# A change to a kernel

A Trainium2 kernel in Tile. Each change is traced through the code before it is run; then its result is given, and at the end why.

## The inputs

From the reference program:

~~~python
D_MODEL = 1024
BATCH = 1
SEQ = 256
DEPTH = 1
N_HEADS = 8
HEAD_DIM = 64
ATTN_WIDTH = N_HEADS * HEAD_DIM
MOBA_BLOCK = 256
MOBA_TOPK = 3
Q_CHUNK = 64
ROPE_THETA = 500000.0
ROT_DIM = HEAD_DIM // 4
CONV_GROUPS = 8
CONV_WIDTH = 512
CONV_K = 3
D_FF = 2816
FFN_CONV_K = 3
GATE_WIDTH = 2 * D_MODEL
IN_WIDTH = 3 * ATTN_WIDTH + 3 * CONV_WIDTH + GATE_WIDTH
DEEPNORM_ALPHA = (2.0 * DEPTH) ** 0.25
DEEPNORM_BETA = (8.0 * DEPTH) ** -0.25
LN_EPS = 1e-5
kernel_name = "hybrid_moba_shortconv_convffn_deepnorm"
_drawn_inputs = setup_inputs
def setup_inputs(seed: int = 0) -> dict:
    key = jax.random.key(seed)
    ks = jax.random.split(key, 16)
    f32 = jnp.float32
    nrm = lambda k, shape, s: jax.random.normal(k, shape, f32) * s
    return {
        "x": jax.random.normal(ks[0], (BATCH, SEQ, D_MODEL), f32),
        "positions": jnp.broadcast_to(jnp.arange(SEQ, dtype=jnp.int32), (BATCH, SEQ)),
        "w_in": nrm(ks[1], (DEPTH, D_MODEL, IN_WIDTH), D_MODEL ** -0.5),
        "b_gate": nrm(ks[2], (DEPTH, GATE_WIDTH), 0.1),
        "w_attn_out": nrm(ks[3], (DEPTH, ATTN_WIDTH, D_MODEL), ATTN_WIDTH ** -0.5),
        "conv_w_mix": nrm(ks[4], (DEPTH, CONV_K, CONV_WIDTH), CONV_K ** -0.5),
        "w_conv_out": nrm(ks[5], (DEPTH, CONV_WIDTH, D_MODEL), CONV_WIDTH ** -0.5),
        "w_o": nrm(ks[6], (DEPTH, D_MODEL, D_MODEL), DEEPNORM_BETA * D_MODEL ** -0.5),
        "ln1_g": 1.0 + nrm(ks[7], (DEPTH, D_MODEL), 0.02),
        "ln1_b": nrm(ks[8], (DEPTH, D_MODEL), 0.02),
        "w_up": nrm(ks[9], (DEPTH, D_MODEL, 2 * D_FF), D_MODEL ** -0.5),
        "conv_w_ffn": nrm(ks[10], (DEPTH, FFN_CONV_K, 2 * D_FF), FFN_CONV_K ** -0.5),
        "w_down": nrm(ks[11], (DEPTH, D_FF, D_MODEL), DEEPNORM_BETA * D_FF ** -0.5),
        "ln2_g": 1.0 + nrm(ks[12], (DEPTH, D_MODEL), 0.02),
        "ln2_b": nrm(ks[13], (DEPTH, D_MODEL), 0.02),
    }
def setup_inputs(seed=0):
    import zlib
    import numpy as np
    out = dict(_drawn_inputs(seed))
    spreads = {}
    factors = {'b_gate': 5.188, 'ln1_g': 2.749, 'ln1_b': 2.867, 'ln2_g': 2.891, 'ln2_b': 2.747}
    for name, (base, spread) in spreads.items():
        noise = np.random.default_rng([zlib.crc32(name.encode()), seed]).standard_normal(out[name].shape)
        drawn = base * np.exp(spread * noise) if base else spread * noise
        out[name] = __import__('jax').numpy.asarray(drawn.astype(out[name].dtype))
    for name, factor in factors.items():
        out[name] = (out[name] * factor).astype(out[name].dtype)
    return out
~~~

## The kernel

This version passes the check below. Parts that the changes do not touch are left out, as marked.

~~~python
import math
from contextlib import ExitStack
import concourse.bass as bass
import concourse.tile as tile
from concourse import mybir
from concourse._compat import with_exitstack
F32 = mybir.dt.float32
F32R = mybir.dt.float32r
BF16 = mybir.dt.bfloat16
I32 = mybir.dt.int32
U16 = mybir.dt.uint16
AF = mybir.ActivationFunctionType
ALU = mybir.AluOpType
P = 128
S = 256
D = 1024
KT = D // P
H = 8
HD = 64
AW = 512
CW = 512
DFF = 2816
NP = DFF // P
ALPHA = 2.0 ** 0.25
EPS = 1e-5
SCALE = 1.0 / math.sqrt(HD)
NEG = -1e30
INV_FREQ = [1.0, 0.1939227432012558, 0.03760603070259094, 0.007292664609849453,
            0.0014142135623842478, 0.00027424818836152554, 5.318295734468848e-05,
            1.0313385246263351e-05]
TWO_PI = 6.283185307179586
PI_LO = 3.1415925
MAGIC = 12582912.0
def two_pi_parts(n, bits):
    parts, rest = [], TWO_PI
    for _ in range(n):
        e = math.floor(math.log2(rest))
        q = 2.0 ** (e - bits + 1)
        c = math.floor(rest / q) * q
        parts.append(c)
        rest -= c
    parts.append(rest)
    return parts
CHUNK = 2048
PIECES = {0: (0, 512, 1280, 1792), 1: (0, 768, 1792)}
OFF_B, OFF_C, OFF_H, OFF_G = 3 * AW, 3 * AW + CW, 3 * AW + 2 * CW, 3 * AW + 3 * CW
TAIL = 8
LAST = 4
# ... lines 49 to 55 stand in the diff
        c, off = len(chunks), 0
        chunks.append([])
        for k, n, blocks in us:
            chunks[c].append(len(units))
            units.append((c, off, k, n, blocks))
            off += k * n
        assert off <= CHUNK
    def mark(name):
        first[name] = len(units)
    def halves(w, c0):
        for half in range(2):
            chunk(*[(2, 512, [(w, k, k + 1, c0, c0 + 512) for k in (4 * half + 2 * u, 4 * half + 2 * u + 1)])
# ... lines 68 to 73 stand in the diff
              (2, 512, [("w_in", k, k + 1, 0, 1024)]),
              (1, 512, [("w_in", k, k + 1, 1024, 1536)]))
    for off in (OFF_H, OFF_C, OFF_B):
        mark(off)
        halves("w_in", off)
    for cb in GATE_BLOCKS:
        mark(("g", cb))
        halves("w_in", OFF_G + cb * 512)
    for nh in range(2):
        for nm in ("co", "ao"):
            mark((nm, nh))
            chunk(*[(2, 512, [(nm, 2 * u, 2 * u + 2, nh * 512, nh * 512 + 512)]) for u in range(2)])
    mark("wo")
    for k in range(0, 8, 2):
# ... lines 88 to 97 stand in the diff
    for d in range((NP - TAIL) // 2, NP // 2):
        if ("dn", d) not in first:
            mark(("dn", d))
            rows("w_dn", 2 * d)
    return chunks, units, first
def transfers(chunks, units):
    out, at = [], 0
    for c, us in enumerate(chunks):
        end = units[us[-1]][1] + units[us[-1]][2] * units[us[-1]][3]
        cuts = PIECES.get(c, (0, end))
        assert cuts[-1] == end
        out.append([])
        for a, b in zip(cuts, cuts[1:]):
            out[c].append((a, b, at))
            at += P * (b - a)
    return out
@with_exitstack
def layer_kernel(ctx: ExitStack, tc: tile.TileContext, x, wpack, cpack, b_gate, ln1_g, ln1_b, ln2_g, ln2_b, out):
    nc = tc.nc
    cst = ctx.enter_context(tc.tile_pool(name="cst", bufs=1))
    big = ctx.enter_context(tc.tile_pool(name="big", bufs=1))
    wp = ctx.enter_context(tc.tile_pool(name="wp", bufs=1))
    tmp = ctx.enter_context(tc.tile_pool(name="tmp", bufs=1))
    psum = ctx.enter_context(tc.tile_pool(name="psum", bufs=4, space=bass.MemoryType.PSUM))
    single = ExitStack()
    ps_pool = single.enter_context(tc.tile_pool(name="qk", bufs=2, space=bass.MemoryType.PSUM))
    ctx.enter_context(tc.manual_schedule())
    def acc_bank(name):
        return psum.tile([P, 512], F32, tag="acc", name=name)
    def ps_bank(name):
        return ps_pool.tile([P, 512], F32, tag="ps", name=name)
    def scratch(shape, name, bufs=None, tag="scr"):
        return tmp.tile(shape, F32, tag=tag, name=name, bufs=bufs or 6)
    halves = None
    xr = None
    RAW_BUFS, HL_BUFS = 3, 9
    RAW_HOMES = {3: "d8", 4: "e8", 5: "rows", 6: "x"}
    EARLY = RAW_BUFS + len(RAW_HOMES)
    chunks, plan_units, U = plan()
    blocks = transfers(chunks, plan_units)
    units = [dict(chunk=c, off=off, shape=(k, n), h=None, l=None) for c, off, k, n, _ in plan_units]
    raws = []
    XR_CHUNK, LN2_CHUNK = 26, 61
    ln2 = None
    def issue_dma(c):
        nonlocal xr, ln2
        while len(raws) <= c and len(raws) < len(chunks):
            i = len(raws)
            if i in RAW_HOMES:
                t = big.tile([P, CHUNK], F32, tag=RAW_HOMES[i], name=f"raw{i}")
            else:
                t = wp.tile([P, CHUNK], F32, tag="raw", name=f"raw{i}", bufs=RAW_BUFS)
            raws.append(t)
            for a, b, off in blocks[i]:
                nc.sync.dma_start(t[:, a:b], wpack[off:off + P * (b - a)].rearrange("(p n) -> p n", p=P))
            if i == XR_CHUNK:
                xr = big.tile([P, 2, D], F32, tag="x", name="xr")
                nc.sync.dma_start(xr, x[0].rearrange("(t p) d -> p t d", p=P))
            if i == LN2_CHUNK:
                ln2 = big.tile([P, 2, D], F32, tag="e8", name="ln2")
                for j, g in enumerate((ln2_g, ln2_b)):
                    nc.sync.dma_start(ln2[:, j, :], bass.AP(tensor=g.tensor, offset=g.offset, ap=[[0, P], [1, D]]))
    LAST_UNITS = [U[("dn", i // 2)] + i % 2 for i in range(NP - LAST, NP)]
# ... lines 161 to 163 left out
    def alloc(u, part, tag):
        k, n = units[u]["shape"]
        if part == "h" and u in LAST_UNITS:
            j = LAST_UNITS.index(u)
            if j < 2:
                wide["d8" if j == 0 else "xT"] = big.tile([P, 1 if j == 0 else LAST - 1, WIDE], F32R,
                                                          tag="d8" if j == 0 else "xT", name=f"wide{j}")
            wide[j] = wide["d8"][:, 0:1] if j == 0 else wide["xT"][:, j - 1:j]
            units[u][part] = wide[j][:, :, 0:n]
        else:
            units[u][part] = wp.tile([P, k, n], F32R, tag=tag, name=f"{tag}{u}", bufs=HL_BUFS)
    def split_start(u):
        issue_dma(units[u]["chunk"] + RAW_BUFS - 1)
        alloc(u, "h", "wh")
        alloc(u, "l", "wl")
        return units[u]["h"], units[u]["l"]
    def split_h(u):
        issue_dma(units[u]["chunk"] + RAW_BUFS - 1)
        alloc(u, "h", "wh")
        nc.scalar.activation(units[u]["h"], raw_of(u), AF.Copy)
    def row_sum(j):
        if j == 0:
            unread.append(scratch([P, 512], "unread"))
        nc.scalar.activation(unread[0], raw_of(LAST_UNITS[j])[:, 0, 512:D], AF.Copy, scale=-1.0 / D, accum_out=rowsum[:, j:j + 1])
# ... lines 188 to 190 left out
    def split_l(u, eng=None):
        alloc(u, "l", "wl")
        (eng or nc.vector).tensor_tensor(units[u]["l"], raw_of(u), units[u]["h"].bitcast(F32), op=ALU.subtract)
    def raw_of(u):
        un = units[u]
        k, n = un["shape"]
        return raws[un["chunk"]][:, un["off"]:un["off"] + k * n].rearrange("p (k n) -> p k n", k=k)
    def split_part(u, k0, k1, eng=None):
        un = units[u]
        hl_split(un["h"][:, k0:k1], un["l"][:, k0:k1], raw_of(u)[:, k0:k1], eng)
    def split(u, eng=None):
        if u < len(units) and units[u]["h"] is None:
            split_start(u)
            split_part(u, 0, units[u]["shape"][0], eng)
        elif u < len(units) and units[u]["l"] is None:
            split_l(u)
    def low(l, src, h):
        nc.vector.tensor_tensor(l, src, h.bitcast(F32), op=ALU.subtract)
    def hl_split(h, l, src, eng=None):
        nc.scalar.activation(h, src, AF.Copy)
        (eng or nc.vector).tensor_tensor(l, src, h.bitcast(F32), op=ALU.subtract)
    issue_dma(1)
    warm = acc_bank("warm")
    def warm_up(n):
        some = nc.const_aps.tensor(1.0, (P, P), BF16)
# ... lines 216 to 221 left out
    nc.gpsimd.affine_select(out=mask[:, 256:384], in_=mask[:, 256:384], compare_op=ALU.is_ge, fill=NEG, base=0,
                            pattern=[[-1, P]], channel_multiplier=1)
    nc.gpsimd.affine_select(out=mask[:, 0:128], in_=mask[:, 0:128], compare_op=ALU.is_ge, fill=NEG, base=0,
# ... lines 225 to 231 left out
    for i, f in enumerate(INV_FREQ):
# ... lines 233 to 236 left out
    xT = big.tile([P, KT, 2, S], F32R, tag="xT", name="xT")
# ... lines 238 to 246 left out
    def rope_tables(part):
        if part == 2:
# ... lines 249 to 251 left out
        if part == 1:
            n, r = RT["n"], RT["r"]
            for c in parts[1:]:
                nc.vector.scalar_tensor_tensor(r, n, -c, r, op0=ALU.mult, op1=ALU.add)
            nc.vector.tensor_scalar(r[:, 0], r[:, 0], math.pi / 2, None, op0=ALU.add)
# ... lines 257 to 265 left out
        for f, ph in ((0, 0.25), (1, 0.0)):
            nc.vector.tensor_scalar(n[:, f], ang, 1.0 / TWO_PI, ph, op0=ALU.mult, op1=ALU.add)
        nc.vector.tensor_scalar(n, n, MAGIC, MAGIC, op0=ALU.add, op1=ALU.subtract)
        for f in range(2):
            nc.vector.scalar_tensor_tensor(r[:, f], n[:, f], -parts[0], ang, op0=ALU.mult, op1=ALU.add)
    def mm3(o, ah, al, bh, bl, start, stop):
        nc.tensor.matmul(o, ah, bh, start=start, stop=False)
        nc.tensor.matmul(o, ah, bl, start=False, stop=False)
        nc.tensor.matmul(o, al, bh, start=False, stop=stop)
    def unit_rows(u, k0, banks, ah, al, first, last, ts=(0, 1)):
        un = units[u]
        nk = un["shape"][0]
        for t in ts:
            for k in range(nk):
                mm3(banks[t], ah[:, k0 + k, t * P:(t + 1) * P], al[:, k0 + k, t * P:(t + 1) * P],
                    un["h"][:, k, :], un["l"][:, k, :], first and k == 0, last and k == nk - 1)
    LA = 4
    QK = [ps_pool.tile([P, 2, AW], F32, tag="qk", name=f"qk{t}") for t in range(2)]
    qkH = qkHT = None
    qkT = big.tile([P, 2, 2, KT, P], F32R, tag="b16", name="qkT")
    vpt = big.tile([P, 3584], F32R, tag="c16", name="vpt")
# ... lines 287 to 289 left out
    def qk_plain(t, m):
        nonlocal qkH
        if qkH is None:
            qkH = big.tile([P, 2, 2, 2 * AW], U16, tag="rows", name="qkH")
        src = QK[t][:, m].bitcast(U16).rearrange("p (h d w) -> p w h d", d=HD, w=2)
# ... lines 295 to 314 left out
    def qk_words(e, t):
        w = QW[e, t] = scratch([P, 2, S], f"qw{e}{t}", tag="pr", bufs=2)
        src = qkHT[:, t].rearrange("p (w m g) q -> p w m (g q)", w=2, m=2)[:, :, :, e * 256:(e + 1) * 256]
# ... lines 318 to 328 left out
    SB, SM, PR = {}, {}, {}
# ... lines 330 to 351 left out
    def masked(p):
        st = tmp.tile([P, 16], F32, tag="st", name=f"st{p}", bufs=4)
# ... lines 354 to 364 left out
    def exps(p):
        sm, st = SM[p]
# ... lines 367 to 372 left out
    def normalize(p):
        pr, st = PR[p]
# ... lines 375 to 388 left out
    def probs_words(p):
        src = halves[:, 1].rearrange("p (h n) -> p h n", h=2)
# ... lines 391 to 430 left out
    done = {"h": 0, "l": 0}
    SPLIT_LAST = U[("up", 0)] + 1
    def slot(u, products=None):
# ... lines 434 to 438 left out
        ahead = AHEAD[u - C0] if 0 <= u - C0 < len(AHEAD) else (LA + 1, LA)
# ... lines 440 to 454 left out
    def evac_v():
        for t in range(2):
            h, _, b = v_parts(t)
# ... lines 458 to 467 left out
    AHEAD = list(zip(STEPS["lah"], STEPS["lal"]))
    def on(engine, step, f, *a):
        u, part = divmod(step, 2)
# ... lines 471 to 518 left out
    banks = [[QK[t][:, m] for t in range(2)] for m in range(2)] + [[acc_bank(f"v{t}") for t in range(2)]]
    def qkv_passes(k, m, ts, ps):
        wh, wl = qkv_weights(k, m)
# ... lines 522 to 528 left out
    w0, wh0, wl0 = (a[:, 0] for a in (raw_of(1), *split_start(1)))
# ... lines 530 to 572 left out
    CB = {}
    z16 = big.tile([P, 4096], U16, tag="e8", name="z16")
    b16 = big.tile([P, 4096], U16, tag="d8", name="b16")
# ... lines 576 to 582 left out
    def z_halves(t):
        dst, src = planes(z16[:, t * 1024:(t + 1) * 1024]), CB["z", t].bitcast(U16).rearrange("p (n w) -> p w n", w=2)
# ... lines 585 to 624 left out
            yT = big.tile([P, 4, 2, S], F32R, tag="e8", name="yT")
# ... lines 626 to 634 left out
    for pr in range(2):
        on(STEPS["c1E"][pr], STEPS["c1"][pr], conv1, pr)
        on(STEPS["bjE"][pr], STEPS["bj"][pr], b_words, pr)
        for e in range(2):
            on(0, STEPS["c2a"][2 * pr + e], conv2_act, pr, e)
            on(1, STEPS["c2d"][2 * pr + e], conv2_dve, pr, e)
        on(1, STEPS["c3"][pr], conv3, pr)
        on(0, STEPS["c4a"][pr], conv4_act, pr)
        on(1, STEPS["c4d"][pr], conv4_dve, pr)
    GB = {}
    gates = None
    def gate_bias(cb):
        GB["b", cb] = scratch([P, 512], f"gb{cb}", tag="gb", bufs=1)
# ... lines 648 to 650 left out
    def gate_sum(cb, t):
        nonlocal gates
        if gates is None:
            gates = big.tile([P, 2, 2 * D], F32, tag="b16", name="gates")
        nc.vector.tensor_tensor(gate_part(cb, t), GB[cb][t], GB["b", cb], op=ALU.add)
    def gate(cb, t):
        nc.scalar.activation(gate_part(cb, t), gate_part(cb, t), AF.Sigmoid)
    for i, cb in enumerate(GATE_BLOCKS):
        on(0, STEPS["gb"][i], gate_bias, cb)
# ... lines 660 to 662 left out
    for nm, off in (("h", OFF_H), ("c", OFF_C), ("b", OFF_B)):
        CB[nm] = [acc_bank(f"{nm}{t}") for t in range(2)]
        for v in range(4):
            slot(U[off] + v, lambda: unit_rows(U[off] + v, 2 * v, CB[nm], xh, xl, v == 0, v == 3))
    for cb in GATE_BLOCKS:
        GB[cb] = [acc_bank(f"g{cb}{t}") for t in range(2)]
        for v in range(4):
            slot(U[("g", cb)] + v, lambda: unit_rows(U[("g", cb)] + v, 2 * v, GB[cb], xh, xl, v == 0, v == 3))
    mT = big.tile([P, 2, KT, S], F32R, tag="c16", name="mT")
    single.close()
    pairs = ctx.enter_context(tc.tile_pool(name="pairs", bufs=2, space=bass.MemoryType.PSUM))
    def ps_pair(name):
        return pairs.tile([P, 2, 512], F32, tag="pair", name=name)
    M = {}
    mixw = big.tile([P, 2, 2048], U16, tag="rows", name="mixw")
    def mix_conv(t, nh):
        c = M["c", t, nh] = scratch([P, 512], f"mc{t}{nh}")
        nc.vector.tensor_tensor(c, M[t, nh][:, 1], gate_part(2 + nh, t), op=ALU.mult)
    def mix_pieces(t, nh):
        cuts = MIX_CUTS.get((t, nh), (0, 512))
        return list(zip(cuts, cuts[1:]))
    def mix_att(t, nh):
        a, c, y = scratch([P, 512], f"ma{t}{nh}"), M["c", t, nh], M.pop((t, nh))
        for c0, c1 in mix_pieces(t, nh):
            nc.vector.tensor_tensor(a[:, c0:c1], y[:, 0, c0:c1], gate_part(nh, t)[:, c0:c1], op=ALU.mult)
            nc.vector.tensor_tensor(c[:, c0:c1], c[:, c0:c1], a[:, c0:c1], op=ALU.add)
    def mix_halves(t, nh):
        for c0, c1 in mix_pieces(t, nh):
            src = M["c", t, nh][:, c0:c1].bitcast(U16).rearrange("p (n w) -> p w n", w=2)
            half, turned_half = (mixw[:, t, 1024 * a + 2 * c0:1024 * a + 2 * c1] for a in range(2))
            if STEPS["yhE"][2 * nh + t]:
                nc.vector.tensor_copy(planes(half), src)
            else:
                nc.scalar.activation(planes(half), src, AF.Copy)
            nc.sync.dma_start_transpose(turned_half.rearrange("p (m q) -> p m q", q=P), half)
    def mix_words(t, nh):
        for c0, c1 in mix_pieces(t, nh):
            src, dst = planes(mixw[:, t, 1024 + 2 * c0:1024 + 2 * c1]), M["c", t, nh][:, c0:c1].bitcast(U16)
            if STEPS["ywE"][2 * nh + t]:
                nc.vector.tensor_copy(dst.rearrange("p (n w) -> p w n", w=2), src)
            else:
                nc.scalar.activation(dst.rearrange("p (n w) -> p n w", w=2), src.rearrange("p w n -> p n w"), AF.Copy)
    def mix_part(a, t, nh, c0, c1):
        return mT[:, a, 4 * nh + c0 // P:4 * nh + c1 // P, t * P:(t + 1) * P]
    def mix_h(t, nh):
        for c0, c1 in mix_pieces(t, nh):
            nc.scalar.activation(mix_part(0, t, nh, c0, c1), M["c", t, nh][:, c0:c1].rearrange("p (j q) -> p j q", q=P), AF.Copy)
    def mix_l(t, nh):
        c = M.pop(("c", t, nh))
        for c0, c1 in mix_pieces(t, nh):
            low(mix_part(1, t, nh, c0, c1), c[:, c0:c1].rearrange("p (j q) -> p j q", q=P), mix_part(0, t, nh, c0, c1))
    Y0 = U[("co", 0)]
    def mixed(t, nh, nm, bank, b):
        for v in range(2):
            unit_rows(U[(nm, nh)] + v, 2 * v, {t: bank}, b[:, :, 0], b[:, :, 1], v == 0, v == 1, ts=(t,))
    for i, (t, nh) in enumerate(((0, 0), (1, 0), (0, 1), (1, 1))):
# ... lines 719 to 725 left out
    for i, (t, nh) in enumerate(((0, 0), (1, 0), (0, 1), (1, 1))):
        M[t, nh] = ps_pair(f"y{t}{nh}")
        slot(Y0 + 2 * i, lambda: mixed(t, nh, "co", M[t, nh][:, 1], yT))
        slot(Y0 + 2 * i + 1, lambda: mixed(t, nh, "ao", M[t, nh][:, 0], aT))
    ln1 = big.tile([P, 2, D], F32, tag="e8", name="ln1")
    for i, g in enumerate((ln1_g, ln1_b)):
        nc.sync.dma_start(ln1[:, i, :], bass.AP(tensor=g.tensor, offset=g.offset, ap=[[0, P], [1, D]]))
    def norm_stats(r, stats, pieces):
        mv = tmp.tile([P, 4], F32, tag="mv", name="mv", bufs=4)
# ... lines 735 to 737 left out
    def norm_apply(o, r, mv, g, b):
        nc.vector.scalar_tensor_tensor(o, r, mv[:, 0:1], g, op0=ALU.subtract, op1=ALU.mult)
        nc.vector.scalar_tensor_tensor(o, o, mv[:, 3:4], b, op0=ALU.mult, op1=ALU.add)
    x1 = None
    x1T = big.tile([P, KT, 2, S], F32R, tag="xT", name="x1T")
    def with_eps(stats):
        nc.vector.tensor_scalar(stats[:, 0, 2:3], stats[:, 0, 2:3], EPS * D, None, op0=ALU.add)
    def residual(t, nh, bank, res, r, stats, piece, c0, c1):
        nc.vector.scalar_tensor_tensor(r[:, c0:c1], res[:, t, c0:c1], ALPHA, bank[:, c0 - nh * 512:c1 - nh * 512],
                                       op0=ALU.mult, op1=ALU.add)
# ... lines 748 to 753 left out
    def turn_x1(t, c0, c1, before, after):
        nc.scalar.activation(planes(piece(before, c0, c1)), x1[:, t, c0:c1].bitcast(U16).rearrange("p (n w) -> p w n", w=2), AF.Copy)
        nc.sync.dma_start_transpose(piece(after, c0, c1).rearrange("p (m q) -> p m q", q=P), piece(before, c0, c1))
    def high(u):
        alloc(u, "h", "wh")
        nc.scalar.activation(units[u]["h"], raw_of(u), AF.Copy)
    def wo_rows(k, t, banks, nhs=(0, 1)):
        un = units[U["wo"] + k]
        for nh in nhs:
            mm3(banks[nh], mT[:, 0, k, t * P:(t + 1) * P], mT[:, 1, k, t * P:(t + 1) * P],
                un["h"][:, 0, nh * 512:(nh + 1) * 512], un["l"][:, 0, nh * 512:(nh + 1) * 512], k == 0, k == 7)
    r1 = [xr[:, t] for t in range(2)]
    st1 = [tmp.tile([P, 4, 6], F32, tag="stats", name=f"stats{t}", bufs=2) for t in range(2)]
    banks = [acc_bank(f"o0{nh}") for nh in range(2)]
    first = [acc_bank(f"o1{nh}") for nh in range(2)]
    def wo_first(k):
        wo_rows(k, 0, banks, (0, 1) if k < 4 else (0,))
        if k == 3:
            wo_rows(0, 1, first)
    u0 = U[("up", 0)]
    for k in range(8):
        slot(U["wo"] + k, lambda: wo_first(k))
    issue_dma(units[U[("up", 0)] + 4]["chunk"] + RAW_BUFS - 2)
    for nh in range(2):
        if nh:
            for k in range(4, 8):
                wo_rows(k, 0, banks, (1,))
        residual(0, nh, banks[nh], xr, r1[0], st1[0], nh, nh * 512, nh * 512 + 512)
        if nh == 0:
            split_l(u0 + 1)
    x1 = big.tile([P, 2, D], F32, tag="rows", name="x1")
    nc.scalar.activation(neghalf2, neghalf, AF.Silu)
    first_words = big.tile([P, 3, D], F32, tag="b16", name="first_words")
    firstH, firstHT, firstW = (first_words[:, i].bitcast(U16) for i in range(3))
    mv = norm_stats(r1[0], st1[0], 2)
    mix_l(1, 1)
    banks = first
    for k in range(1, 4):
        wo_rows(k, 1, banks)
        if k < 3:
            high(u0 + 3 + k)
    for h0, pieces in ((0, X1_PIECES[:2]), (512, X1_PIECES[2:])):
        hh = slice(h0, h0 + 512)
        nc.vector.scalar_tensor_tensor(x1[:, 0, hh], r1[0][:, hh], mv[:, 0:1], ln1[:, 0, hh], op0=ALU.subtract, op1=ALU.mult)
        for c0, c1 in pieces:
            nc.vector.scalar_tensor_tensor(x1[:, 0, c0:c1], x1[:, 0, c0:c1], mv[:, 3:4], ln1[:, 1, c0:c1],
                                           op0=ALU.mult, op1=ALU.add)
            if h0:
                high(u0 + 2)
            turn_x1(0, c0, c1, firstH, firstHT)
    for nh in range(2):
        for k in range(4, 8):
            wo_rows(k, 1, banks, (nh,))
    def first_parts(i):
        c0, c1 = X1_PIECES[i]
        j = slice(c0 // P, c1 // P)
        return x1T[:, j, 0, 0:P], x1T[:, j, 1, 0:P], first_words[:, 2, c0:c1].rearrange("p (j t) -> p j t", t=P)
    def first_high(i):
        c0, c1 = X1_PIECES[i]
        h, _, w = first_parts(i)
        nc.scalar.activation(piece(firstW, c0, c1).rearrange("p (n w) -> p n w", w=2),
                             planes(piece(firstHT, c0, c1)).rearrange("p w n -> p n w"), AF.Copy)
        nc.scalar.activation(h, w, AF.Copy)
    def first_low(i):
        h, l, w = first_parts(i)
        low(l, w, h)
    FT = {}
    PB = {}
# ... lines 822 to 828 stand in the diff
        for a, j in ((0, i), (1, NP + i)):
            nc.scalar.activation(PB["c", i][a], PB[i][:, a * S:(a + 1) * S], AF.Copy, scale=w_ffn(2, j))
    def ffn1_dve(i):
        pb = PB[i]
        for a, j in ((0, i), (1, NP + i)):
            c = PB["c", i][a]
            nc.vector.scalar_tensor_tensor(c[:, 1:S], pb[:, a * S:a * S + S - 1], w_ffn(1, j), c[:, 1:S],
                                           op0=ALU.mult, op1=ALU.add)
            nc.vector.scalar_tensor_tensor(c[:, 2:S], pb[:, a * S:a * S + S - 2], w_ffn(0, j), c[:, 2:S],
                                           op0=ALU.mult, op1=ALU.add)
    def ffn2_act(i):
        PB["s", i] = scratch([P, S], f"fs{i}")
        nc.scalar.activation(PB["s", i], PB["c", i][0], AF.Silu)
    def ffn2_dve(i):
        PB["f", i] = scratch([P, S], f"ff{i}")
        nc.vector.tensor_tensor(PB["f", i], PB.pop(("s", i)), PB.pop(("c", i))[1], op=ALU.mult)
    def ffn3_act(i):
        nc.scalar.activation(f_tile(i)[:, 0, :], PB["f", i], AF.Copy)
    def ffn3_dve(i):
        ft = f_tile(i)
        nc.vector.tensor_tensor(ft[:, 1, :], PB.pop(("f", i)), ft[:, 0, :].bitcast(F32), op=ALU.subtract)
    UT = {}
    ACT_JOINS = (4, 6, 9, 15, 17, 21)
    def rows_halves(c, t):
        if c not in UT:
            UT[c] = big.tile([P, 4096], U16, tag="d8" if c % 2 else "x", name=f"up16_{c}")
        half = UT[c][:, t * 1024:(t + 1) * 1024]
        nc.scalar.activation(half.rearrange("p (w n) -> p w n", w=2),
                             PB["rows", c][t].bitcast(U16).rearrange("p (n w) -> p w n", w=2), AF.Copy)
        turned = UT[c][:, 2048:4096].rearrange("p (m t q) -> p m t q", t=2, q=P)
        nc.sync.dma_start_transpose(turned[:, :, t], half)
    def rows_words(c, i):
        PB[2 * c + i] = scratch([P, 512], f"pb{2 * c + i}")
        src = UT[c][:, 2048:4096].rearrange("p (w i n) -> p i w n", w=2, i=2)[:, i]
        dst = PB[2 * c + i].bitcast(U16)
        if 2 * c + i in ACT_JOINS:
            nc.scalar.activation(dst.rearrange("p (n w) -> p n w", w=2), src.rearrange("p w n -> p n w"), AF.Copy)
        else:
            nc.vector.tensor_copy(dst.rearrange("p (n w) -> p w n", w=2), src)
    def nothing(*_):
        pass
    def words_act(i):
        if i in ACT_JOINS:
            rows_words(i // 2, i % 2)
    def words_dve(i):
        if i not in ACT_JOINS:
            rows_words(i // 2, i % 2)
# ... lines 876 to 882 stand in the diff
    first_low(0)
    high(u0 + 3)
    split_l(u0 + 5)
    first_high(1)
    residual(1, 1, banks[1], xr, r1[1], st1[1], 1, 512, 1024)
    high(u0 + 6)
    mv = norm_stats(r1[1], st1[1], 2)
    first_low(1)
    first_high(2)
    x1w = big.tile([P, 3, D], F32, tag="c16", name="x1w")
    x1H, x1HT, x1W = (x1w[:, i].bitcast(U16) for i in range(3))
    for c0, c1 in X1_PIECES:
        nc.vector.tensor_scalar(x1[:, 1, c0:c1], r1[1][:, c0:c1], mv[:, 0:1], mv[:, 3:4], op0=ALU.subtract, op1=ALU.mult)
        turn_x1(1, c0, c1, x1H, x1HT)
    first_low(2)
    high(u0 + 7)
    for v in (2, 3):
        split_l(u0 + v)
    issue_dma(units[u0 + 4]["chunk"] + RAW_BUFS - 1)
    def x1_join(i):
        c0, c1 = X1_PIECES[i]
        src, dst = planes(piece(x1HT, c0, c1)), piece(x1W, c0, c1)
        if i in (0, 2):
            nc.vector.tensor_copy(dst.rearrange("p (n w) -> p w n", w=2), src)
        else:
            nc.scalar.activation(dst.rearrange("p (n w) -> p n w", w=2), src.rearrange("p w n -> p n w"), AF.Copy)
    def x1_scale(c0, c1):
        for k in range(c0 // P, c1 // P):
            turned = x1w[:, 2, k * P:(k + 1) * P]
            nc.vector.tensor_scalar(turned, turned, ln1_col(0, k), ln1_col(1, k), op0=ALU.mult, op1=ALU.add)
    def x1_parts(c0, c1):
        j = slice(c0 // P, c1 // P)
        return x1T[:, j, 0, P:2 * P], x1T[:, j, 1, P:2 * P], x1w[:, 2, c0:c1].rearrange("p (j t) -> p j t", t=P)
    def x1_high(c0, c1):
        h, _, w = x1_parts(c0, c1)
        nc.scalar.activation(h, w, AF.Copy)
    def x1_low(c0, c1):
        h, l, w = x1_parts(c0, c1)
        low(l, w, h)
    def block_rows(c, v, t, bank):
        unit_rows(U[("up", c)] + v, 2 * v, {t: bank}, x1T[:, :, 0], x1T[:, :, 1], v == 0, v == 3, ts=(t,))
    first = [[], []]
    for t in range(2):
        for c in range(2):
            first[c].append(acc_bank(f"u{c}{t}"))
            PB["rows", c] = first[c]
    def first_rows(part, c, row, v):
        for k in range(2):
            nc.tensor.matmul(first[c][0], x1T[:, 2 * v + k, row, 0:P], units[u0 + 4 * c + v][part][:, k, :],
                             start=part == "h" and row == k == v == 0, stop=part == "l" and k == 1 and v == 3)
    for v in (0, 1):
        for part, row in (("h", 0), ("l", 0), ("h", 1)):
            for c in range(2):
                first_rows(part, c, row, v)
    for part, c, row, v in (("h", 0, 0, 2), ("h", 0, 0, 3), ("h", 0, 1, 2), ("h", 0, 1, 3), ("h", 1, 0, 2), ("h", 1, 1, 2),
                            ("l", 0, 0, 2), ("l", 0, 0, 3), ("h", 1, 0, 3), ("h", 1, 1, 3)):
        first_rows(part, c, row, v)
# ... lines 940 to 944 left out
    x1_high(256, 512)
    x1_low(0, 256)
    x1_join(2)
    x1_low(256, 512)
    x1_scale(512, 768)
    x1_high(512, 768)
    x1_scale(768, D)
    x1_high(768, D)
    x1_low(512, 768)
    x1_low(768, D)
    issue_dma(units[u0 + 8]["chunk"] + 1)
    rows_halves(0, 0)
    for v in range(4):
        block_rows(0, v, 1, first[0][1])
    for v in (2, 3):
        split_l(u0 + 4 + v)
        first_rows("l", 1, 0, v)
    issue_dma(units[u0 + 8]["chunk"] + 2)
    for v in range(8, 11):
        split(u0 + v)
    rows_halves(0, 1)
    rows_halves(1, 0)
    for v in range(4):
        block_rows(1, v, 1, first[1][1])
    split(u0 + 11)
# ... lines 970 to 977 stand in the diff
            for nh in nhs:
                mm3(dacc[t][nh], ft[:, 0, t * P:(t + 1) * P], ft[:, 1, t * P:(t + 1) * P],
                    un["h"][:, 0, nh * 512:(nh + 1) * 512], un["l"][:, 0, nh * 512:(nh + 1) * 512],
                    i == 0, i == (NP - 1 if t == 0 else NP - LAST - 1 if nh else NP - TAIL - 1))
    def down_on(i, bank, c0, c1):
        un = units[U[("dn", i // 2)] + i % 2]
        ft = f_tile(i)
        for a, w in ((0, "h"), (0, "l"), (1, "h")):
            src = wide[i - NP + LAST] if c1 > D and w == "h" else un[w]
# ... lines 987 to 1000 stand in the diff
    STAGES_FIRST = (1, 3, 5, 8, 10, 13)
    LATER = {18: (0, 1, 2, 3), 19: (-1, 1, 2, 3), 20: (0, 1, 2, 4), 21: (0, 1, 3, 4)}
# ... lines 1003 to 1046 stand in the diff
                pair = ps_pair(f"u{c}")
# ... lines 1048 to 1053 stand in the diff
    late = {NP - 4: (0,), NP - 3: (0,), NP - 2: (0,), NP - 1: ()}
    for k in range(TAIL):
        i = NP - TAIL + k
        if k < TAIL - LAST:
            down(i, (0,))
            down(i, (1,), (1,))
        else:
            down(i, (0,), late[i])
        slot(tail_from + k, steps.pop(tail_from + k, []))
    for i, nh in ((NP - 4, 1), (NP - 3, 1), (NP - 1, 0), (NP - 2, 1), (NP - 1, 1)):
        down(i, (0,), (nh,))
    assert not steps
    sums = tmp.tile([P, 8], F32, tag="sums", name="sums", bufs=1)
    def seed(c, o, bank, cc):
        nc.vector.scalar_tensor_tensor(o, x1[:, 1, cc], ALPHA, bank, op0=ALU.mult, op1=ALU.add,
                                       accum_out=sums[:, c:c + 1] if c else None)
    cols3 = (slice(0, 512), slice(512, 768), slice(768, D))
    seed(0, dacc[1][0], dacc[1][0], cols3[0])
    pairs = [ps_pair(f"e{c}") for c in range(2)]
    tail_banks = (dacc[1][0], *(pair[:, 0, 0:256] for pair in pairs))
    for c in (1, 2):
        seed(c, tail_banks[c], dacc[1][1][:, 256 * c - 256:256 * c], cols3[c])
    r0 = x1[:, 0]
    stats = tmp.tile([P, 4, 6], F32, tag="stats", name="rstats", bufs=2)
    for nh in range(2):
        residual(0, nh, dacc[0][nh], x1, r0, stats, nh, nh * 512, nh * 512 + 512)
    mv = norm_stats(r0, stats, 2)
    row_total = pairs[1][:, 0, 256:258]
    nc.vector.tensor_scalar(row_total[:, 0:1], sums[:, 1:2], sums[:, 2:3], -1.0 / D, op0=ALU.add, op1=ALU.mult)
    nc.vector.memset(row_total[:, 1:2], 0.0)
    for c in range(2):
        cc = slice(c * 512, (c + 1) * 512)
        norm_apply(r0[:, cc], r0[:, cc], mv, ln2[:, 0, cc], ln2[:, 1, cc])
        rows = P // 4
        for a in range(0, P, rows):
            nc.sync.dma_start(out[0, a:a + rows, cc], r0[a:a + rows, cc])
# ... lines 1090 to 1094 left out
    res = wp.tile([P, CHUNK], F32, tag="raw", name="res", bufs=RAW_BUFS)
    stats = tmp.tile([P, 4, 6], F32, tag="stats", name="rstats1", bufs=2)
    mv = tmp.tile([P, 4], F32, tag="mv", name="mv", bufs=4)
    centred = scratch([P, 256], "centred")
    def scaled(c):
        nc.vector.scalar_tensor_tensor(res[:, cols3[c]], tail_banks[c], sums[:, 4:5], ln2[:, 0, cols3[c]],
                                       op0=ALU.add, op1=ALU.mult)
    for half in range(2):
        nc.vector.bn_stats(stats[:, half, :], tail_banks[0][:, half * 256:half * 256 + 256])
# ... lines 1104 to 1106 left out
    for e, seen, total in ((1, 5, 6), (0, 6, 4)):
        nc.vector.tensor_scalar(sums[:, total:total + 1], row_total[:, e:e + 1], sums[:, seen:seen + 1], None, op0=ALU.add)
# ... lines 1109 to 1116 left out
    for cc in (slice(0, 256), slice(256, 640), slice(640, D)):
        nc.vector.scalar_tensor_tensor(res[:, cc], res[:, cc], mv[:, 3:4], ln2[:, 1, cc], op0=ALU.mult, op1=ALU.add)
        nc.sync.dma_start(out[0, P:2 * P, cc], res[:, cc])
_INS = ['x', 'b_gate', 'ln1_g', 'ln1_b', 'ln2_g', 'ln2_b']
def packed(inputs):
    import numpy as np
    f = {k: np.asarray(v) for k, v in inputs.items()}
    mats = dict(xT=f["x"][0].T, w_in=f["w_in"][0], ao=f["w_attn_out"][0], co=f["w_conv_out"][0], w_o=f["w_o"][0],
                w_up=f["w_up"][0], w_dn=f["w_down"][0])
    chunks, units, _ = plan()
    rows = np.zeros((len(chunks), P, CHUNK), np.float32)
    for c, off, k, n, blocks in units:
        for w, k0, k1, c0, c1 in blocks:
            m = (k1 - k0) * (c1 - c0)
            rows[c, :, off:off + m] = mats[w][k0 * P:k1 * P, c0:c1].reshape(k1 - k0, P, c1 - c0).transpose(1, 0, 2).reshape(P, m)
            off += m
    wpack = np.concatenate([rows[c, :, a:b].ravel() for c, cuts in enumerate(transfers(chunks, units)) for a, b, _ in cuts])
# ... lines 1134 to 1137 left out
    return dict(wpack=wpack, cpack=np.ascontiguousarray(cpack))
def kernel(**inputs):
# ... lines 1140 to 1144 left out
    for name, a in {**{n: np.ascontiguousarray(inputs[n]) for n in _INS}, **packed(inputs)}.items():
        arrays[f"in_{name}"] = a
        aps[name] = nc.dram_tensor(f"in_{name}", a.shape, mybir.dt.from_np(a.dtype), kind="ExternalInput").ap()
    o = nc.dram_tensor("out_0", (1, S, D), F32, kind="ExternalOutput").ap()
# ... lines 1149 to 1152 left out
~~~

## The check

Each version is built for the chip and then run in the instruction-level simulator with its race detector on. The run must end, and the outputs must be finite and agree with the reference within bounds. A version can fail by a data race, a semaphore race, a deadlock, NaN or inf, wrong values, a read of memory that it has not written, or a refusal by the build. The simulator fills memory that was never written with NaN and refuses most reads of bytes that still belong to an earlier tile. Tile gives a tile its slot at its first write; tiles of one tag take their slots in the order in which the code first writes them, while other ready work may be reordered; a deadlock over slots is found when the kernel is built.

## Change 1, to the kernel above

~~~diff
--- before.py
+++ after.py
@@ -49,7 +49,8 @@
 WIDE = D + 128
 GATE_BLOCKS = (0, 2, 1, 3)
 MIX_CUTS = {(0, 1): (0, 256, 512)}
-DOWN = {c: (2 * c - 8, 2 * c - 7) for c in range(4, 11)}
+G = 4
+DOWN = {6: (0, 1, 2, 3), 7: (4, 5, 6, 7), 8: (8, 9), 9: (10, 11), 10: (12, 13)}
 def plan():
     chunks, units, first = [], [], {}
     def chunk(*us):
@@ -68,6 +69,8 @@
                     for u in range(2)])
     def rows(w, k):
         chunk(*[(1, D, [(w, k + u, k + u + 1, 0, D)]) for u in range(2)])
+    def up_blocks(k, c):
+        return [("w_up", k, k + 1, a + (2 * c + i) * P, a + (2 * c + i + 1) * P) for i in range(2) for a in (0, DFF)]
     mark("qkv")
     for k in range(KT):
         chunk((1, S, [("xT", k, k + 1, 0, S)]),
@@ -88,10 +91,13 @@
         rows("w_o", k)
     for c in range(NP // 2):
         mark(("up", c))
-        for half in range(2):
-            chunk(*[(2, 512, [("w_up", k, k + 1, a + (2 * c + i) * P, a + (2 * c + i + 1) * P)
-                              for k in (4 * half + 2 * u, 4 * half + 2 * u + 1)
-                              for i in range(2) for a in (0, DFF)]) for u in range(2)])
+        if c == G:
+            for v in range(4):
+                chunk((1, 512, up_blocks(2 * v, c)), (1, 512, up_blocks(2 * v, c + 1)),
+                      (2, 512, up_blocks(2 * v + 1, c + 1) + up_blocks(2 * v + 1, c)))
+        elif c != G + 1:
+            for half in range(2):
+                chunk(*[(2, 512, up_blocks(k, c) + up_blocks(k + 1, c)) for k in (4 * half, 4 * half + 2)])
         for d in DOWN.get(c, ())[::2]:
             mark(("dn", d // 2))
             rows("w_dn", d)
@@ -822,7 +828,7 @@
     def f_tile(i):
         g = i // 8
         if g not in FT:
-            FT[g] = big.tile([P, 8, 2, S], F32R, tag=("b16", "c16", "b16")[g], name=f"f{g}")
+            FT[g] = big.tile([P, 8, 2, S], F32R, tag=("c16", "b16", "c16")[g], name=f"f{g}")
         return FT[g][:, i % 8]
     def ffn1_act(i):
         PB["c", i] = [scratch([P, S], f"fc{i}_{a}", tag="fc", bufs=4) for a in range(2)]
@@ -876,7 +882,8 @@
     def rows_act(c):
         for t in range(2):
             rows_halves(c, t)
-    FFN = ((words_act, words_dve), (ffn1_act, ffn1_dve), (ffn2_act, ffn2_dve), (ffn3_act, ffn3_dve), (rows_act, nothing))
+    FFN = ((words_act, words_dve), (ffn1_act, ffn1_dve), (ffn2_act, ffn2_dve), (ffn3_act, ffn3_dve), (rows_act, nothing),
+           (nothing, lambda i: g_first(i)), (rows_act, nothing))
     split_l(u0 + 4)
     residual(1, 0, banks[0], xr, r1[1], st1[1], 0, 0, 512)
     first_high(0)
@@ -970,8 +977,95 @@
     rows_halves(1, 1)
     nc.vector.tensor_tensor(x1[:, 1], x1[:, 1], ln1[:, 0], op=ALU.mult)
     nc.vector.tensor_tensor(x1[:, 1], x1[:, 1], ln1[:, 1], op=ALU.add)
-    dacc = [[acc_bank(f"d{t}{nh}") for nh in range(2)] for t in range(2)]
+    GROUP = {}
+    G_ORDER = [(("p1", "p2", "p7", "p5"), ("p3", "p6", "p4"))] * 4
+    START = {0: (0, 1, 2, 3), 1: (1, 2, 3, 4), 2: (2, 3, 4, 5), 3: (3, 4, 5, 6), 8: (18, 20, 21, 22), 9: (19, 21, 22, 23), 10: (20, 22, 23, 24), 11: (21, 23, 24, 25), 12: (23, 24, 25, 26), 13: (24, 25, 26, 27)}
+    AHEAD_G = {}
+    G_STAGES_FIRST = ()
+    AFTER = {}
+    def group_terms():
+        w0, w1 = (w.rearrange("p (v e t) -> p v e t", e=2, t=P) for w in (first_words[:, 2], x1w[:, 2]))
+        raw = [scratch([P, 512], f"gx{i}") for i in range(4)]
+        t1, t2, t3, t4 = (r.rearrange("p (v t) -> p v t", t=P) for r in raw)
+        nc.vector.tensor_tensor(t1, w1[:, :, 0], w1[:, :, 1], op=ALU.subtract)
+        nc.vector.tensor_tensor(t3, w0[:, :, 0], w1[:, :, 0], op=ALU.subtract)
+        nc.vector.tensor_tensor(t2, t1, w0[:, :, 0], op=ALU.subtract)
+        nc.vector.tensor_tensor(t4, t2, w0[:, :, 1], op=ALU.add)
+        GROUP["raw"] = (t1, t2, t3, t4)
+    def group_terms_h():
+        GROUP["x"] = big.tile([P, 4, 4, 2, P], F32R, tag="b16", name="gxT")
+        for i in GX_ORDER:
+            nc.scalar.activation(GROUP["x"][:, i, :, 0], GROUP["raw"][i], AF.Copy)
+    def group_terms_l():
+        for i in GX_ORDER:
+            low(GROUP["x"][:, i, :, 1], GROUP["raw"][i], GROUP["x"][:, i, :, 0])
+    GX_ORDER = (2, 0, 3, 1)
+    def group_x(i, v, a):
+        if i < 4:
+            return GROUP["x"][:, i, v, a]
+        row, odd = ((0, 0), (0, 1), (1, 1))[i - 4]
+        return x1T[:, 2 * v + odd, a, row * P:(row + 1) * P]
+    GW = [dict() for _ in range(4)]
+    def g_raw(v):
+        return raws[units[U[("up", G)] + 3 * v]["chunk"]]
+    def g_alloc(v, name, part, tag, k):
+        t = GW[v][name, part] = wp.tile([P, k, 512], F32R, tag=tag, name=f"{tag}g{name}{v}", bufs=HL_BUFS)
+        return t.rearrange("p k n -> p (k n)")
+    def g_src(v, name):
+        return dict(b=g_raw(v)[:, 0:512], ba=g_raw(v)[:, 1024:2048], ta=GROUP["ta"][:, v % 2], tb=g_raw(v)[:, 0:1024])[name]
+    def g_high(v, name):
+        if "ta" not in GROUP:
+            GROUP["ta"] = big.tile([P, 2, 1024], F32, tag="e8", name="gta")
+        r, ta = g_raw(v), GROUP["ta"][:, v % 2]
+        if name == "ta":
+            nc.vector.tensor_tensor(ta, r[:, 0:1024], r[:, 512:1536], op=ALU.add)
+        if name == "tb":
+            if ("b", "l") not in GW[v]:
+                g_low(v, "b")
+            nc.vector.tensor_tensor(r[:, 512:1024], ta[:, 0:512], r[:, 1024:1536], op=ALU.add)
+            nc.vector.tensor_tensor(r[:, 0:512], r[:, 512:1024], r[:, 1536:2048], op=ALU.add)
+        src = g_src(v, name)
+        nc.scalar.activation(g_alloc(v, name, "h", "wh", 1 if name == "b" else 2), src, AF.Copy)
+    def g_low(v, name):
+        if (name, "l") in GW[v]:
+            return
+        l = g_alloc(v, name, "l", "wl", 1 if name == "b" else 2)
+        h = GW[v][name, "h"].rearrange("p k n -> p (k n)")
+        nc.vector.tensor_tensor(l, g_src(v, name), h.bitcast(F32), op=ALU.subtract)
+        if name == "tb":
+            issue_dma(units[U[("up", G)] + 3 * v]["chunk"] + RAW_BUFS)
+    PRODUCTS = dict(p1=(4, "b", 0), p2=(5, "ba", 1), p3=(3, "ba", 0), p4=(6, "tb", 0), p5=(0, "ta", 0), p6=(1, "tb", 1), p7=(2, "ta", 1))
+    def g_products(v, names):
+        if not GROUP.get("banks"):
+            pair = ps_pair("ga")
+            acc = [acc_bank(f"g{i}") for i in range(4)]
+            GROUP["banks"] = dict(p1=pair[:, 0], p2=pair[:, 1], p7=acc[0], p5=acc[1], p6=acc[2], p4=acc[3])
+        if "p3" in names and "p3" not in GROUP["banks"]:
+            GROUP["banks"]["p3"] = ps_pair("gb")[:, 0]
+        for name in names:
+            i, w, k = PRODUCTS[name]
+            h, l = (GW[v][w, part][:, k] for part in "hl")
+            mm3(GROUP["banks"][name], group_x(i, v, 0), group_x(i, v, 1), h, l, v == 0, v == 3)
+    def g_first(i):
+        b = GROUP["banks"]
+        if i == 0:
+            GROUP["c"] = [scratch([P, 512], f"gc{j}", tag="pr" if j < 2 else "scr", bufs=2 if j < 2 else None) for j in range(4)]
+            nc.scalar.activation(GROUP["c"][1], b["p1"], AF.Copy)
+            nc.vector.tensor_tensor(GROUP["c"][0], b["p2"], GROUP["c"][1], op=ALU.add)
+            PB["rows", G] = [GROUP["c"][0], GROUP["c"][3]]
+            PB["rows", G + 1] = [GROUP["c"][1], GROUP["c"][2]]
+            return
+        c = GROUP["c"]
+        nc.vector.tensor_tensor(c[1], b["p6"], c[1], op=ALU.add)
+        nc.vector.tensor_tensor(c[3], b["p7"], c[1], op=ALU.add)
+        nc.vector.tensor_tensor(c[2], b["p5"], c[3], op=ALU.subtract)
+        nc.vector.tensor_tensor(c[1], b["p5"], c[1], op=ALU.subtract)
+        nc.vector.tensor_tensor(c[3], b["p4"], c[3], op=ALU.add)
+        nc.vector.tensor_tensor(c[1], b["p3"], c[1], op=ALU.add)
+    dacc = []
     def down(i, ts=(0, 1), nhs=(0, 1)):
+        if not dacc:
+            dacc.extend([acc_bank(f"d{t}{nh}") for nh in range(2)] for t in range(2))
         un = units[U[("dn", i // 2)] + i % 2]
         ft = f_tile(i)
         for t in ts:
@@ -987,14 +1081,33 @@
             n = min(c1, src.shape[2]) - c0
             nc.tensor.matmul(bank[:, 0:n], ft[:, a, P:2 * P], src[:, 0, c0:c0 + n], start=False, stop=a == 1 and i == NP - 1,
                              skip_group_check=True)
-    seq = []
+    group_terms()
+    group_terms_h()
+    group_terms_l()
+    seq, highs, lows, base = [], [], [], []
+    def entry(kind, i, tasks):
+        seq.append((kind, i))
+        base.append(len(highs))
+        highs.extend(h for h, _ in tasks)
+        lows.extend(l for _, l in tasks)
+    def unit_task(u):
+        return (lambda: split_h(u)), (lambda: split_l(u))
+    def group_task(v, name):
+        return (lambda: g_high(v, name)), (lambda: g_low(v, name))
     for c in range(2, NP // 2):
-        down_units = [("d", d, U[("dn", d // 2)] + d % 2) for d in DOWN.get(c, ())]
-        seq.extend([("u", (c, v), U[("up", c)] + v) for v in range(4)])
-        seq.extend(down_units)
+        if c == G:
+            for v in range(4):
+                entry("g", (v, 0), [group_task(v, n) for n in ("b", "ba", "ta")])
+                entry("g", (v, 1), [group_task(v, "tb")])
+        elif c != G + 1:
+            for v in range(4):
+                entry("u", (c, v), [unit_task(U[("up", c)] + v)])
+        for d in DOWN.get(c, ()):
+            entry("d", d, [unit_task(U[("dn", d // 2)] + d % 2)])
     tail_from = len(seq)
     for d in range(NP - TAIL, NP):
-        seq.append(("t", d, U[("dn", d // 2)] + d % 2))
+        entry("t", d, [unit_task(U[("dn", d // 2)] + d % 2)])
+    base.append(len(highs))
     END_FROM = tail_from - 6
     AHEAD_END = [(5, 6), (6, 5), (7, 6), (8, 7), (7, 6), (8, 6), (7, 6), (7, 7), (6, 6), (4, 5), (8, 4), (9, 2), (9, 2), (9, 4)]
     SUMS_AT = [5, 8, 5, 8]
@@ -1003,44 +1116,48 @@
     steps = {}
     def step(k, *stages):
         steps.setdefault(k, []).extend(stages)
-    def tile_steps(k, i):
-        for st in (1, 2, 3):
-            step(k + st, (st, i))
-    for k, (kind, i, u) in enumerate(seq):
+    for k, (kind, i) in enumerate(seq):
         if kind == "u" and i[1] == 3:
-            step(k, (4, i[0]))
+            step(k + (i[0] == G + 2), (4, i[0]))
             for e in range(2):
-                at_step = k + 3 + e
-                for st, later in zip((0, 1, 2, 3), LATER.get(2 * i[0] + e, (0, 1, 2, 3))):
-                    step(at_step + later, (st, 2 * i[0] + e))
-    for i in range(4):
-        step(i, (0, i))
-        tile_steps(i, i)
-    done = {"h": u0 + 12 - seq[0][2], "l": u0 + 12 - seq[0][2]}
+                n = 2 * i[0] + e
+                if n not in START:
+                    for st, later in zip((0, 1, 2, 3), LATER.get(n, (0, 1, 2, 3))):
+                        step(k + 3 + e + later, (st, n))
+        if kind == "g" and i == (3, 1):
+            step(k, (5, 1))
+            step(k + 1, (6, G), (6, G + 1))
+    for n, at_steps in START.items():
+        for st, k in enumerate(at_steps):
+            step(k, (st, n))
+    done = {"h": 4, "l": 4}
     def slot(k, stages):
         for st, i in stages:
             FFN[st][0](i)
         end = k - END_FROM
-        ahead = (LA, LA) if k < 20 else (LA + 1, LA + 1) if end < 0 else AHEAD_END[min(end, len(AHEAD_END) - 1)]
-        while done["h"] < min(len(seq), k + ahead[0] + 2):
-            split_h(seq[done["h"]][2])
+        ahead = AHEAD_G.get(k, (LA, LA) if k < 20 else (LA + 1, LA + 1)) if end < 0 else AHEAD_END[min(end, len(AHEAD_END) - 1)]
+        own = base[k + 1] - 1
+        while done["h"] < min(len(highs), own + ahead[0] + 2):
+            highs[done["h"]]()
             done["h"] += 1
         for j in range(LAST):
             if SUMS_AT[j] == end:
                 row_sum(j)
-        if end in STAGES_FIRST:
+        if end in STAGES_FIRST or k in G_STAGES_FIRST:
             for st, i in stages:
                 FFN[st][1](i)
-        while done["l"] < min(len(seq), k + ahead[1] + 1):
-            split_l(seq[done["l"]][2])
+        while done["l"] < min(len(highs), own + ahead[1] + 1):
+            lows[done["l"]]()
             done["l"] += 1
         for j in range(LAST):
             if SUMS_AT[j] + 3 == end:
                 sum_columns(j)
-        if end not in STAGES_FIRST:
+        if end not in STAGES_FIRST and k not in G_STAGES_FIRST:
             for st, i in stages:
                 FFN[st][1](i)
-    for k, (kind, i, u) in enumerate(seq[:tail_from]):
+        for f in AFTER.get(k, ()):
+            f()
+    for k, (kind, i) in enumerate(seq[:tail_from]):
         if kind == "u":
             c, v = i
             if v == 0:
@@ -1048,6 +1165,11 @@
                 PB["rows", c] = [pair[:, t] for t in range(2)]
             for t in range(2):
                 block_rows(c, v, t, pair[:, t])
+        elif kind == "g":
+            v, part = i
+            g_products(v, G_ORDER[v][part])
+            if i == (3, 0):
+                g_first(0)
         else:
             down(i)
         slot(k, steps.pop(k, []))
~~~

### Trace

1. The hunks in order.
 - Constants: `G = 4`; `DOWN` moved to blocks 6..10.
 - `plan`: `up_blocks`. Block 4 becomes four chunks, each holding blocks 4 and 5 of two k tiles; block 5 has no chunks of its own.
 - `f_tile` tags become c16, b16, c16. `FFN` gains stages 5 and 6.
 - New group code: `gx` scratch (tag scr), `gxT` (b16), `gta` (e8), wh/wl tiles, `ga`/`gb` pairs, four acc banks, `gc` (pr and scr). `dacc` becomes lazy.
 - `seq` with `base`, `highs`, `lows`; `START`; `slot`; the main loop.

2. Chunk numbers.
 - qkv 0-7, H/C/B 8-13, gates 14-21, co/ao 22-25, wo 26-29, up 0..3 30-37, group 38-41.
 - Block 6 42-43 with dn 44-45; block 7 46-47 with 48-49; 50-51 and 52; 53-54 and 55; 56-57 and 58; tail 59-62.
 - `XR_CHUNK = 26` and `LN2_CHUNK = 61` still fall at wo and in the tail. The group took four chunks where two blocks took 2+2, so the total is unchanged. `U[("up", 5)]` is unmarked, but the new loop skips it through `elif c != G + 1`.

3. Is the algebra right? One group chunk holds B11 at 0:512, B12 at 512:1024, B22 at 1024:1536, B21 at 1536:2048. The third unit lists `c + 1` first, so that order holds.
 - t1=A21-A22, t3=A11-A21, t2=t1-A11, t4=t2+A12. ta=[B11+B12, B12+B22]; tb=[sum of all four, B11+B12+B22].
 - p1+p2 = A11·B11+A12·B21 = C11.
 - U2=p6+p1 = (A21-A22)(B11+B12+B22) - A11(B12+B22). U3=U2+p7 = A21·B11 - A22(B11+B12+B22).
 - U3+p4 = A21·B11+A22·B21 = C21. p5-U3 = A21·B12+A22·B22 = C22. p5-U2+p3 = A11·B12+A12·B22 = C12.
 - `PB["rows", G] = [c0, c3]` and `[c1, c2]` are C11, C21 and C12, C22. The indices in `PRODUCTS` (ba 0 = B22, ba 1 = B21, tb 0 = all four) agree.

4. Does the in-place tb destroy data still wanted? `r[:, 512:1024]` and `r[:, 0:512]` are overwritten after ta has read them. The b low part reads `r[:, 0:512]`; `if ("b", "l") not in GW[v]: g_low(v, "b")` does that first, and the b high (ACT) was emitted three tasks earlier, so Tile orders the write after it. ba uses 1024:2048, which stays intact. The low of ta reads `gta[:, v % 2]`, rewritten only eight tasks later.

5. Steps of `seq`: blocks 2, 3 at 0-7; group 8-15; block 6 at 16-19, downs 0-3 at 20-23; block 7 at 24-27, downs 4-7 at 28-31; 32-37, 38-43, 44-49; `tail_from` = 50, as in the old 36+14. END_FROM, LATER and AHEAD_END therefore keep their meaning.

6. Raw slots (three).
 - Block 3 highs on chunks 36 and 37 issue 38 and 39. `g_low(0,"tb")` calls `issue_dma(41)`, whose loop also issues 40 (slot of 37) and 41 (slot of 38, all its reads emitted by then).
 - Is 40 issued before v=2's first high, task 8 of the group? Highs reach own+5 and lows own+4; a step of three tasks makes a high lead the last emitted low by at most 4, so low 3 (tb of v=0) precedes high 8. `raws[40]` exists.
 - Lows of v=1 and v=2 issue 42 and 43, and `split_h` on chunk 42 issues 44 itself. Such a DMA waits for DVE lows that precede the word joins two or more steps later, so the transposes behind it on the sync queue form no cycle with those joins.

7. wh/wl slots (nine). At slot (v,0) ba is still needed for p3, so the live range is own-1..own+5, seven tiles. Alloc own+5 replaces own-4, whose products are already on TensorE. The early b low inside tb's high does not reorder wl: at lag 4, the next low is exactly b. Both halves of a step's weights were emitted in the preceding slot, since own grows by at most 3.

8. PSUM: four acc banks and two pairs, eight banks.
 - `ga` takes u2's slot, read by `rows_act(2)` at step 3; `gb` takes u3's, read at 7. The acc banks u00..u11 were read by the `rows_halves` calls before the loop. First writes run p1, p2, p7 (g0), p5 (g1), then p3 (gb), p6 (g2), p4 (g3): tag order kept.
 - Each product owns a bank, and `mm3(..., v == 0, v == 3)` starts it once. The PSUM page says a `first_mm` clears the whole bank's bits on the quadrants that the matmul writes, here all four, so separate banks matter, and they hold here.
 - `g_first(0)` at step 14 reads p1 and p2 after v=3 part 0; `g_first(1)` at 15 reads the rest. u6 takes ga at 16, `dacc` the acc banks at `down(0)`, step 20, u7 takes gb at 24. All follow those reads. Each vector instruction has one PSUM input, as the PSUM page's one-tensor-input rule wants.

9. big tags.
 - b16: first_words, last read in `group_terms`; gxT, last read at 15; f1, first written by `ffn3_act(8)` at 22.
 - c16: x1w, last read in `group_terms`; f0 from step 3, last read by `down(7)` at 31; f2 from tile 16's ffn3 at 41.
 - e8: ln1, last read before `group_terms`; gta to step 15; ln2 at chunk 61. gta is 2·1024·4 = 8 KiB and gxT 16 KiB, equal to earlier holders of those tags.
 - x and d8: UT[4], UT[5] written at 16; UT[4] read at 18, 19; UT[6] written at 20 through `k + (i[0] == G + 2)`. UT[5] read at 20, 21; UT[7] written at 27. UT[6] read at 23, 24.

10. Scratch. The gx tiles die in `group_terms_l`, before the loop. From step 15 with six scr slots: gc3 s0, gc2 s1, pb8 s2, pb9 s3, pb10 s4, fs8 s5, ff8 s0 (gc3 read at 16), pb11 s1, fs9 s2 (pb8 read at 20); ff9, fs10, ff10, pb12 and fs11 then take the slots of fs8 and pb9 (read at 21) and of ff8, fs9 and pb10 (read at 22). Each slot is freed by an instruction earlier in the code. gc0 and gc1 use pr, [P, 512], the size of qw.

11. Are inputs written before reads? `first_words[:, 2]` holds row 0 joined by `first_high`; `x1w[:, 2]` is scaled by `x1_scale` before `group_terms`. Downs 0..13 run at 20..49; their ffn3 stages finish earlier (tile 7 at 14, tile 13 at 27). Order (e, v, t) in the rearrange matches k = 2v+e in `x1T[:, 2 * v + odd]`.

12. Rounding: sums of three or four terms are formed in fp32 and then split high/low with three products, so error grows by a small factor over the direct product. The check's bound is not printed; finite fp32-like error is expected.

13. Weighing: no step left a fault open. The riskiest new access is the overwrite of `r[:, 0:512]` by tb, closed by the guarded `g_low(v, "b")`; next are the scr slots around step 21, closed by the count in step 10. The version is expected to pass, with left-out lines and rounding as the remaining risk.

Verdict before the run: it passes the check (chance of passing: 85 in 100).

### Result

The version passed the check.

## Why change 1 passed

A near version deadlocked:

~~~text
DeadlockException: Deadlock detected!
Tile up16_6_2386 (needed by I-2387, InstActivation from kernel.py::862) is waiting for a slot of tag 'x' of pool 'big' (bufs=1); all of that tag's slots are held by up16_4_2326.
If the tiles on a line above must be live at the same time, raise bufs= for their tag or give some of them another tag.
  line 1271, in kernel: with tile.TileContext(nc) as tc:
~~~

From that version to this one:

~~~diff
--- before.py
+++ after.py
@@ -980,5 +980,5 @@
     GROUP = {}
     G_ORDER = [(("p1", "p2", "p7", "p5"), ("p3", "p6", "p4"))] * 4
-    START = {0: (0, 1, 2, 3), 1: (1, 2, 3, 4), 2: (2, 3, 4, 5), 3: (3, 4, 5, 6), 8: (19, 20, 21, 22), 9: (20, 21, 22, 23), 10: (21, 22, 23, 24), 11: (22, 23, 24, 25)}
+    START = {0: (0, 1, 2, 3), 1: (1, 2, 3, 4), 2: (2, 3, 4, 5), 3: (3, 4, 5, 6), 8: (18, 20, 21, 22), 9: (19, 21, 22, 23), 10: (20, 22, 23, 24), 11: (21, 23, 24, 25), 12: (23, 24, 25, 26), 13: (24, 25, 26, 27)}
     AHEAD_G = {}
     G_STAGES_FIRST = ()
@@ -1119,5 +1119,5 @@
     for k, (kind, i) in enumerate(seq):
         if kind == "u" and i[1] == 3:
-            step(k, (4, i[0]))
+            step(k + (i[0] == G + 2), (4, i[0]))
             for e in range(2):
                 n = 2 * i[0] + e
~~~

The near version broke at tag `x` of pool `big`, with one slot. `rows_halves` gives even blocks that tag (`"d8" if c % 2 else "x"`), so `up16_6` can be written only after every read of `up16_4`. The last of those reads are `rows_words(4, 0)` and `rows_words(4, 1)`, stage 0 of tiles 8 and 9.

Here `START` puts them at steps 18 and 19. Block 6's last "u" entry is k = 19, and `step(k + (i[0] == G + 2), (4, i[0]))` moves `rows_act(6)` to step 20, after both reads.

The near version had `step(k, (4, i[0]))`, so step 19, and `8: (19, ...)`, `9: (20, ...)`. In slot 19 stage 4 runs its `nc.scalar.activation` before tile 8's vector join, and tile 9's join, on ScalarE because 9 is in `ACT_JOINS`, comes a step later. The write waited for a slot that later code had to free. The message names the pair: `up16_6_2386`, needed by I-2387, an InstActivation, waits while `up16_4_2326` holds all the slots of tag `x`.

The deciding rule, one slot per tag until its readers finish, with each engine's order fixed by `tc.manual_schedule()` so that a later read on the same engine cannot go first, comes from the message, the pool code and the kernel's schedule. The later starts for tiles 12 and 13 lie behind step 20 too; which of the edited lines alone would suffice was not run.

On a chip. No chip run of this version is shown, and a pass in the simulator leaves that open.

The trace in hindsight. Step 9 decided it: "UT[4] read at 18, 19; UT[6] written at 20", which recounts correctly. Step 13 ranked the tb overwrite as the riskiest access; the near run shows tag `x` broke first.

At least three statements of the trace are false, none of them fatal. Step 9 says "gta to step 15". Slot 12 has own = 18, so highs reach 23 (tb of v=3) and lows reach 22 (ta of v=3); `gta` is last read in slot 12. Step 2 says that `U[("up", 5)]` is unmarked, but `mark(("up", c))` stands before the `if` and runs for block 5 too, at the same unit as block 6. Step 11 gives the rearrange order as (e, v, t); the code has `(v e t)`, and it is that order which gives k = 2v+e.

Step 12 rested on a guess about the bound; the pass settles it for these inputs in the simulator. The slot counts of steps 7, 8 and 10 also stood at the build.

To carry over. When a change reorders the steps of a staged kernel under `manual_schedule`, list for each single-slot tag the last read of the old tile and the first write of the next, with step numbers and the order inside a step, and where the read is on the write's engine, or waits for work behind the write, require the read to come first in the code.
